# Small spacer tensors in the SBUF allocation of the hi/lo operand buffers

A Trainium2 kernel in raw Bass, reviewed for correctness before it was run.

## The reference

~~~python
import jax, jax.numpy as jnp
from jax import lax
import numpy as np
import jax
import jax.numpy as jnp
D_MODEL = 1024
BATCH = 1
SEQ = 256
DEPTH = 1
EPS = 1e-6
CONV_WIDTH = D_MODEL
CONV_K = 3
GDN_HEADS = 8
GDN_DK = 128
GDN_DV = 128
GDN_CONV_K = 4
GDN_CHUNK = 64
GDN_QK = GDN_HEADS * GDN_DK
GDN_VW = GDN_HEADS * GDN_DV
D_FF = 256 * ((8 * D_MODEL // 3 + 255) // 256)
FFN_CONV_K = 3
IN_SPLITS = (CONV_WIDTH, CONV_WIDTH, CONV_WIDTH, GDN_QK, GDN_QK, GDN_VW, GDN_VW, GDN_HEADS, GDN_HEADS, D_MODEL, D_MODEL)
IN_WIDTH = sum(IN_SPLITS)
def _split_points():
    pts, acc = [], 0
    for w in IN_SPLITS[:-1]:
        acc += w
        pts.append(acc)
    return pts
def rmsnorm(x, g):
    xf = x.astype(jnp.float32)
    y = xf * lax.rsqrt(jnp.mean(xf * xf, axis=-1, keepdims=True) + EPS)
    return (y * g.astype(jnp.float32)).astype(x.dtype)
def l2norm(x):
    return x * lax.rsqrt(jnp.sum(x * x, axis=-1, keepdims=True) + EPS)
def causal_dwconv(x, w):
    K = w.shape[0]
    S = x.shape[1]
    xp = jnp.pad(x, ((0, 0), (K - 1, 0), (0, 0)))
    return sum(xp[:, j:j + S] * w[j] for j in range(K))
def short_conv_branch(bg, cg, xv, conv_w):
    return bg * causal_dwconv(cg * xv, conv_w)
def gated_delta_rule_chunked(q, k, v, g, beta):
    Bsz, S, H, dk = q.shape
    dv = v.shape[-1]
    C = GDN_CHUNK
    N = S // C
    def chunks(t):
        return t.reshape(Bsz, N, C, H, *t.shape[3:]).swapaxes(2, 3)
    q, k, v, g, beta = (chunks(t) for t in (q, k, v, g, beta))
    G = jnp.cumsum(g, axis=-1)
    tril = jnp.tril(jnp.ones((C, C), dtype=bool))
    strict = jnp.tril(jnp.ones((C, C), dtype=bool), -1)
    decay = jnp.exp(jnp.where(tril, G[..., :, None] - G[..., None, :], -jnp.inf))
    k_beta = k * beta[..., None]
    v_beta = v * beta[..., None]
    L = jnp.where(strict, jnp.einsum('bnhid,bnhjd->bnhij', k_beta, k) * decay, 0.0)
    eye = jnp.eye(C, dtype=q.dtype)
    rhs = jnp.concatenate([v_beta, k_beta * jnp.exp(G)[..., None]], axis=-1)
    sol = lax.linalg.triangular_solve(eye + L, rhs, left_side=True, lower=True)
    u, w = sol[..., :dv], sol[..., dv:]
    A_qk = jnp.einsum('bnhid,bnhjd->bnhij', q, k) * decay
    q_dec = q * jnp.exp(G)[..., None]
    G_last = G[..., -1:]
    k_dec = k * jnp.exp(G_last - G)[..., None]
    def step(state, inp):
        q_c, k_c, u_c, w_c, A_c, gl = inp
        v_new = u_c - jnp.einsum('bhcd,bhde->bhce', w_c, state)
        o = jnp.einsum('bhcd,bhde->bhce', q_c, state) + jnp.einsum('bhij,bhje->bhie', A_c, v_new)
        state = state * jnp.exp(gl)[..., None] + jnp.einsum('bhcd,bhce->bhde', k_c, v_new)
        return state, o
    xs = tuple(jnp.moveaxis(t, 1, 0) for t in (q_dec, k_dec, u, w, A_qk, G_last))
    state0 = jnp.zeros((Bsz, H, dk, dv), dtype=q.dtype)
    _, o = lax.scan(step, state0, xs)
    return o.transpose(1, 0, 3, 2, 4).reshape(Bsz, S, H, dv)
def gdn_branch(q, k, v, z, a, b, conv_w, A_log, dt_bias, norm_g):
    Bsz, S, _ = q.shape
    dtype = q.dtype
    f32 = jnp.float32
    qkv = jax.nn.silu(causal_dwconv(jnp.concatenate([q, k, v], axis=-1), conv_w))
    q, k, v = jnp.split(qkv, [GDN_QK, 2 * GDN_QK], axis=-1)
    q = l2norm(q.reshape(Bsz, S, GDN_HEADS, GDN_DK).astype(f32)) * (GDN_DK ** -0.5)
    k = l2norm(k.reshape(Bsz, S, GDN_HEADS, GDN_DK).astype(f32))
    v = v.reshape(Bsz, S, GDN_HEADS, GDN_DV).astype(f32)
    beta = jax.nn.sigmoid(b.astype(f32))
    g = -jnp.exp(A_log.astype(f32)) * jax.nn.softplus(a.astype(f32) + dt_bias.astype(f32))
    o = gated_delta_rule_chunked(q, k, v, g, beta)
    o = o * lax.rsqrt(jnp.mean(o * o, axis=-1, keepdims=True) + EPS) * norm_g.astype(f32)
    o = o * jax.nn.silu(z.reshape(Bsz, S, GDN_HEADS, GDN_DV).astype(f32))
    return o.reshape(Bsz, S, GDN_VW).astype(dtype)
def conv_ffn(h, w_up, conv_w, w_down):
    up = causal_dwconv(h @ w_up, conv_w)
    gate, val = jnp.split(up, [D_FF], axis=-1)
    return (jax.nn.silu(gate) * val) @ w_down
def first_inputs(seed: int = 0) -> dict:
    key = jax.random.key(seed)
    ks = jax.random.split(key, 16)
    f32 = jnp.float32
    nrm = lambda k, shape, scale: jax.random.normal(k, shape, f32) * scale
    x = jax.random.normal(ks[0], (BATCH, SEQ, D_MODEL), f32)
    norm_mix_g = 1.0 + nrm(ks[1], (DEPTH, D_MODEL), 0.02)
    w_in = nrm(ks[2], (DEPTH, D_MODEL, IN_WIDTH), D_MODEL ** -0.5)
    conv_a_w = nrm(ks[3], (DEPTH, CONV_K, CONV_WIDTH), CONV_K ** -0.5)
    gdn_conv_w = nrm(ks[4], (DEPTH, GDN_CONV_K, 2 * GDN_QK + GDN_VW), GDN_CONV_K ** -0.5)
    gdn_A_log = jnp.log(jax.random.uniform(ks[5], (DEPTH, GDN_HEADS), f32, 1.0, 16.0))
    dt = jnp.exp(jax.random.uniform(ks[6], (DEPTH, GDN_HEADS), f32, np.log(1e-3), np.log(1e-1)))
    gdn_dt_bias = dt + jnp.log(-jnp.expm1(-dt))
    gdn_norm_g = 1.0 + nrm(ks[7], (DEPTH, GDN_DV), 0.02)
    w_a_out = nrm(ks[8], (DEPTH, CONV_WIDTH, D_MODEL), CONV_WIDTH ** -0.5)
    w_b_out = nrm(ks[9], (DEPTH, GDN_VW, D_MODEL), GDN_VW ** -0.5)
    w_o = nrm(ks[10], (DEPTH, D_MODEL, D_MODEL), D_MODEL ** -0.5)
    norm_ffn_g = 1.0 + nrm(ks[11], (DEPTH, D_MODEL), 0.02)
    w_up = nrm(ks[12], (DEPTH, D_MODEL, 2 * D_FF), D_MODEL ** -0.5)
    ffn_conv_w = nrm(ks[13], (DEPTH, FFN_CONV_K, 2 * D_FF), FFN_CONV_K ** -0.5)
    w_down = nrm(ks[14], (DEPTH, D_FF, D_MODEL), D_FF ** -0.5)
    norm_final_g = 1.0 + nrm(ks[15], (D_MODEL,), 0.02)
    return {"x": x, "norm_mix_g": norm_mix_g, "w_in": w_in, "conv_a_w": conv_a_w,
            "gdn_conv_w": gdn_conv_w, "gdn_A_log": gdn_A_log, "gdn_dt_bias": gdn_dt_bias,
            "gdn_norm_g": gdn_norm_g, "w_a_out": w_a_out, "w_b_out": w_b_out, "w_o": w_o,
            "norm_ffn_g": norm_ffn_g, "w_up": w_up, "ffn_conv_w": ffn_conv_w, "w_down": w_down,
            "norm_final_g": norm_final_g}
def first_block(x, norm_mix_g, w_in, conv_a_w, gdn_conv_w, gdn_A_log, gdn_dt_bias, gdn_norm_g,
              w_a_out, w_b_out, w_o, norm_ffn_g, w_up, ffn_conv_w, w_down, norm_final_g):
    pts = _split_points()
    for l in range(DEPTH):
        h = rmsnorm(x, norm_mix_g[l])
        proj = h @ w_in[l]
        bg, cg, xv, q, k, v, z, a, b, ga, gb = jnp.split(proj, pts, axis=-1)
        y_a = short_conv_branch(bg, cg, xv, conv_a_w[l]) @ w_a_out[l]
        y_b = gdn_branch(q, k, v, z, a, b, gdn_conv_w[l], gdn_A_log[l], gdn_dt_bias[l],
                         gdn_norm_g[l]) @ w_b_out[l]
        mix = jax.nn.sigmoid(ga) * y_a + jax.nn.sigmoid(gb) * y_b
        x = x + mix @ w_o[l]
        h = rmsnorm(x, norm_ffn_g[l])
        x = x + conv_ffn(h, w_up[l], ffn_conv_w[l], w_down[l])
    return rmsnorm(x, norm_final_g)
ATT_GROUPS = ((128, 1), (512, 4), (2048, 16))
ATT_HEADS_PER_GROUP = 4
ATT_HEADS = ATT_HEADS_PER_GROUP * len(ATT_GROUPS)
ATT_HEAD_DIM = 128
ATT_BLOCK = 128
ATT_W = ATT_HEADS * ATT_HEAD_DIM
ATT_OUT_W = ATT_HEADS_PER_GROUP * ATT_HEAD_DIM
RET_HEADS = 4
RET_QK_DIM = D_MODEL // RET_HEADS
RET_V_DIM = 2 * D_MODEL // RET_HEADS
RET_QK_W = RET_HEADS * RET_QK_DIM
RET_V_W = RET_HEADS * RET_V_DIM
RET_CHUNK = 128
D_FF_2 = 4 * D_MODEL
IN_SPLITS_2 = (ATT_W, ATT_W, ATT_W, RET_QK_W, RET_QK_W, RET_V_W, RET_V_W, D_MODEL, D_MODEL)
IN_W = sum(IN_SPLITS_2)
def rmsnorm_2(x, g):
    xf = x.astype(jnp.float32)
    y = xf * lax.rsqrt(jnp.mean(xf * xf, axis=-1, keepdims=True) + EPS)
    return (y * g.astype(jnp.float32)).astype(x.dtype)
def alibi_slopes(n_heads):
    return jnp.asarray(2.0 ** (-8.0 * np.arange(1, n_heads + 1, dtype=np.float32) / n_heads), dtype=jnp.float32)
def dilated_group(q, k, v, slopes, window, dilation):
    B, S, H, Dh = q.shape
    span = dilation * ATT_BLOCK
    s_pad = -(-S // span) * span
    L = s_pad // dilation
    nb = L // ATT_BLOCK
    reach = window // dilation
    def to_blocks(t):
        t = jnp.pad(t, ((0, 0), (0, s_pad - S), (0, 0), (0, 0)))
        t = t.reshape(B, L, dilation, H, Dh).transpose(0, 2, 3, 1, 4)
        return t.reshape(B, dilation, H, nb, ATT_BLOCK, Dh)
    def with_prev(t):
        prev = jnp.pad(t, ((0, 0), (0, 0), (0, 0), (1, 0), (0, 0), (0, 0)))[:, :, :, :-1]
        return jnp.concatenate([prev, t], axis=4)
    qb = to_blocks(q)
    kb = with_prev(to_blocks(k))
    vb = with_prev(to_blocks(v))
    s = jnp.einsum('brhnqd,brhnkd->brhnqk', qb, kb, preferred_element_type=jnp.float32) * (Dh ** -0.5)
    qi = jnp.arange(ATT_BLOCK)[:, None]
    kj = jnp.arange(2 * ATT_BLOCK)[None, :]
    dist = ATT_BLOCK + qi - kj
    blk = jnp.arange(nb)[:, None, None]
    valid = (dist >= 0) & (dist <= reach) & ((blk - 1) * ATT_BLOCK + kj >= 0)
    bias = -slopes[:, None, None] * (dist * dilation).astype(jnp.float32)
    s = jnp.where(valid[None, None, None], s + bias[None, None, :, None], -jnp.inf)
    m = jnp.max(s, axis=-1)
    p = jnp.exp(s - m[..., None])
    den = jnp.sum(p, axis=-1)
    o = jnp.einsum('brhnqk,brhnkd->brhnqd', p, vb.astype(jnp.float32)) / den[..., None]
    lse = m + jnp.log(den)
    o = o.reshape(B, dilation, H, L, Dh).transpose(0, 3, 1, 2, 4).reshape(B, s_pad, H, Dh)[:, :S]
    lse = lse.reshape(B, dilation, H, L).transpose(0, 3, 1, 2).reshape(B, s_pad, H)[:, :S]
    return o, lse
def retention(q, k, v):
    B, S, H, dk = q.shape
    dv = v.shape[-1]
    C = RET_CHUNK
    N = S // C
    log_g = jnp.log(1.0 - 2.0 ** (-5.0 - jnp.arange(H, dtype=jnp.float32)))
    idx = jnp.arange(C, dtype=jnp.float32)
    diff = idx[:, None] - idx[None, :]
    decay = jnp.where(diff >= 0, jnp.exp(log_g[:, None, None] * jnp.maximum(diff, 0.0)), 0.0)
    xi = jnp.exp(log_g[None, :] * (idx[:, None] + 1.0))
    zeta = jnp.exp(log_g[None, :] * (C - 1.0 - idx[:, None]))
    g_chunk = jnp.exp(log_g * C)
    qc = q.astype(jnp.float32).reshape(B, N, C, H, dk)
    kc = (k.astype(jnp.float32) * (dk ** -0.5)).reshape(B, N, C, H, dk)
    vc = v.astype(jnp.float32).reshape(B, N, C, H, dv)
    s = jnp.einsum('bnqhd,bnkhd->bnhqk', qc, kc) * decay[None, None]
    inner = jnp.einsum('bnhqk,bnkhv->bnqhv', s, vc)
    kz = kc * zeta[None, None, :, :, None]
    def step(state, xs):
        q_i, kz_i, v_i = xs
        cross = jnp.einsum('bqhd,bhdv->bqhv', q_i, state)
        state = state * g_chunk[None, :, None, None] + jnp.einsum('bkhd,bkhv->bhdv', kz_i, v_i)
        return state, cross
    state0 = jnp.zeros((B, H, dk, dv), jnp.float32)
    _, cross = lax.scan(step, state0, (qc.transpose(1, 0, 2, 3, 4), kz.transpose(1, 0, 2, 3, 4), vc.transpose(1, 0, 2, 3, 4)))
    cross = cross.transpose(1, 0, 2, 3, 4) * xi[None, None, :, :, None]
    return (inner + cross).reshape(B, S, H, dv)
def head_groupnorm(o, g, b):
    B, S, H, dv = o.shape
    mu = jnp.mean(o, axis=-1, keepdims=True)
    var = jnp.mean(jnp.square(o - mu), axis=-1, keepdims=True)
    y = ((o - mu) * lax.rsqrt(var + EPS)).reshape(B, S, H * dv)
    return y * g.astype(jnp.float32) + b.astype(jnp.float32)
def second_inputs(seed: int = 0) -> dict:
    key = jax.random.key(seed)
    ks = jax.random.split(key, 14)
    def nrm(k, shape, scale):
        return scale * jax.random.normal(k, shape, jnp.float32)
    return {
        'x': nrm(ks[0], (BATCH, SEQ, D_MODEL), 1.0),
        'norm1_g': 1.0 + nrm(ks[1], (DEPTH, D_MODEL), 0.02),
        'w_in': nrm(ks[2], (DEPTH, D_MODEL, IN_W), D_MODEL ** -0.5),
        'q_norm_g': 1.0 + nrm(ks[3], (DEPTH, ATT_HEADS, ATT_HEAD_DIM), 0.02),
        'k_norm_g': 1.0 + nrm(ks[4], (DEPTH, ATT_HEADS, ATT_HEAD_DIM), 0.02),
        'ret_gn_g': 1.0 + nrm(ks[5], (DEPTH, RET_V_W), 0.02),
        'ret_gn_b': nrm(ks[6], (DEPTH, RET_V_W), 0.02),
        'w_proj_a': nrm(ks[7], (DEPTH, ATT_OUT_W, D_MODEL), ATT_OUT_W ** -0.5),
        'w_proj_b': nrm(ks[8], (DEPTH, RET_V_W, D_MODEL), RET_V_W ** -0.5),
        'w_out': nrm(ks[9], (DEPTH, D_MODEL, D_MODEL), D_MODEL ** -0.5),
        'norm2_g': 1.0 + nrm(ks[10], (DEPTH, D_MODEL), 0.02),
        'w_up': nrm(ks[11], (DEPTH, D_MODEL, D_FF_2), D_MODEL ** -0.5),
        'w_down': nrm(ks[12], (DEPTH, D_FF_2, D_MODEL), D_FF_2 ** -0.5),
    }
def second_block(x, norm1_g, w_in, q_norm_g, k_norm_g, ret_gn_g, ret_gn_b, w_proj_a, w_proj_b, w_out, norm2_g, w_up, w_down):
    B, S, _ = x.shape
    slopes = alibi_slopes(ATT_HEADS)
    bounds = np.cumsum((0,) + IN_SPLITS_2).tolist()
    for l in range(DEPTH):
        xn = rmsnorm_2(x, norm1_g[l])
        wl = w_in[l]
        qa, ka, va, qr, kr, vr, gr, gate_a, gate_b = [xn @ wl[:, bounds[i]:bounds[i + 1]] for i in range(len(IN_SPLITS_2))]
        qa = rmsnorm_2(qa.reshape(B, S, ATT_HEADS, ATT_HEAD_DIM), q_norm_g[l])
        ka = rmsnorm_2(ka.reshape(B, S, ATT_HEADS, ATT_HEAD_DIM), k_norm_g[l])
        va = va.reshape(B, S, ATT_HEADS, ATT_HEAD_DIM)
        outs, lses = [], []
        for gi, (window, dilation) in enumerate(ATT_GROUPS):
            hs = slice(gi * ATT_HEADS_PER_GROUP, (gi + 1) * ATT_HEADS_PER_GROUP)
            o, lse = dilated_group(qa[:, :, hs], ka[:, :, hs], va[:, :, hs], slopes[hs], window, dilation)
            outs.append(o)
            lses.append(lse)
        alpha = jax.nn.softmax(jnp.stack(lses, axis=0), axis=0)
        o_a = jnp.sum(alpha[..., None] * jnp.stack(outs, axis=0), axis=0).reshape(B, S, ATT_OUT_W).astype(x.dtype)
        o_r = retention(qr.reshape(B, S, RET_HEADS, RET_QK_DIM), kr.reshape(B, S, RET_HEADS, RET_QK_DIM),
                        vr.reshape(B, S, RET_HEADS, RET_V_DIM))
        o_r = (head_groupnorm(o_r, ret_gn_g[l], ret_gn_b[l]) * jax.nn.silu(gr.astype(jnp.float32))).astype(x.dtype)
        y = jax.nn.sigmoid(gate_a) * (o_a @ w_proj_a[l]) + jax.nn.sigmoid(gate_b) * (o_r @ w_proj_b[l])
        x = x + y @ w_out[l]
        xn2 = rmsnorm_2(x, norm2_g[l])
        x = x + jnp.square(jax.nn.relu(xn2 @ w_up[l])) @ w_down[l]
    return x
def setup_inputs(seed=0):
    out = dict(first_inputs(seed))
    for name, value in second_inputs(seed + 1).items():
        if name != "x":
            out[name + "_2"] = value
    return out
def reference(
    x, norm_mix_g, w_in, conv_a_w, gdn_conv_w, gdn_A_log, gdn_dt_bias, gdn_norm_g, w_a_out,
    w_b_out, w_o, norm_ffn_g, w_up, ffn_conv_w, w_down, norm_final_g, norm1_g_2, w_in_2,
    q_norm_g_2, k_norm_g_2, ret_gn_g_2, ret_gn_b_2, w_proj_a_2, w_proj_b_2, w_out_2, norm2_g_2,
    w_up_2, w_down_2,
):
    x = first_block(
        x, norm_mix_g, w_in, conv_a_w, gdn_conv_w, gdn_A_log, gdn_dt_bias, gdn_norm_g, w_a_out,
        w_b_out, w_o, norm_ffn_g, w_up, ffn_conv_w, w_down, norm_final_g,
    )
    return second_block(
        x, norm1_g_2, w_in_2, q_norm_g_2, k_norm_g_2, ret_gn_g_2, ret_gn_b_2, w_proj_a_2,
        w_proj_b_2, w_out_2, norm2_g_2, w_up_2, w_down_2,
    )
_drawn_inputs = setup_inputs
def setup_inputs(seed=0):
    import zlib
    import numpy as np
    out = dict(_drawn_inputs(seed))
    spreads = {}
    factors = {'gdn_norm_g': 7.382,
     'norm_ffn_g': 3.359,
     'norm1_g_2': 3.732,
     'q_norm_g_2': 8.0,
     'k_norm_g_2': 8.0,
     'ret_gn_g_2': 21.916,
     'ret_gn_b_2': 21.526,
     'norm2_g_2': 11.662}
    for name, (base, spread) in spreads.items():
        noise = np.random.default_rng([zlib.crc32(name.encode()), seed]).standard_normal(out[name].shape)
        drawn = base * np.exp(spread * noise) if base else spread * noise
        out[name] = jnp.asarray(drawn.astype(out[name].dtype))
    for name, factor in factors.items():
        out[name] = (out[name] * factor).astype(out[name].dtype)
    return out
~~~

## The kernel before

This version passed the check below.

Parts that the change does not touch are left out, as marked.

~~~python
from contextlib import ExitStack
import numpy as np
import concourse.bass as bass
from concourse import mybir
ALU = mybir.AluOpType
ACT = mybir.ActivationFunctionType
AX = mybir.AxisListType
F32 = mybir.dt.float32
F32R = mybir.dt.float32r
P = 128
D = 1024
S = 256
KT = D // P
EPS = 1e-6
H1 = 8
FF1 = 2816 // P
HA, HG = 12, 4
RH = 4
BIG = 1e30
NEG = -1e30
SCALE = float(P) ** -0.5
def plan():
# ... lines 23 to 41 left out
SEQ = plan()
NB = len(SEQ)
AT = {key: n for n, key in enumerate(SEQ)}
COL1 = {"b": 0, "c": 8, "x": 16, "q": 24, "k": 32, "v": 40, "z": 48}
COL2 = {"qa": 0, "ka": 12, "va": 24, "qr": 36, "kr": 44, "vr": 52, "gr": 68, "ta": 84, "tb": 92}
def pairs(kind, j):
    two = [(k, c) for k in range(KT) for c in (2 * j, 2 * j + 1)]
    if kind in COL1:
        return "w_in", [(k, COL1[kind] + c) for k, c in two]
    if kind in ("ga", "gb"):
        return "w_gates", [(k, (0 if kind == "ga" else 8) + c) for k, c in two]
    if kind in ("wa", "wb"):
        return {"wa": "w_a_out", "wb": "w_b_out"}[kind], two
    if kind in ("wo", "w2"):
        every = [(k, c) for k in range(4) for c in range(KT)]
        every += [(k, c) for q in range(4) for k in range(4, KT) for c in (2 * q, 2 * q + 1)]
        return {"wo": "w_o", "w2": "w_out_2"}[kind], every[16 * j:16 * j + 16]
    if kind == "u1":
        return "w_up", [(k, c) for k in range(KT) for c in (j, FF1 + j)]
    if kind == "d1":
        every = [(k, c) for g in (0, 8) for q in range(4) for k in range(g, g + 8) for c in (2 * q, 2 * q + 1)]
        every += [(k, c) for c in range(KT) for k in range(16, FF1)]
        return "w_down", every[16 * j:16 * j + 16]
    if kind in COL2:
        return "w_in_2", [(k, COL2[kind] + c) for k, c in two]
    if kind == "pa":
        return "w_proj_a_2", [(k, c) for c in range(4 * j, 4 * j + 4) for k in range(4)]
    if kind == "pb":
        return "w_proj_b_2", [(8 * (j % 2) + k, 2 * (j // 2) + c) for k in range(8) for c in range(2)]
    if kind == "u2":
        return "w_up_2", two
    return "w_down_2", [(8 * (j // 4) + k, 2 * (j % 4) + c) for k in range(8) for c in range(2)]
PAR = {}
_at = 0
for _name, _n in (("g_mix", 8), ("conv_a", 24), ("conv_g", 96), ("g_ffn", 8), ("conv_f", 132), ("g_fin", 8),
                  ("g_n1", 8), ("g_q", 12), ("g_k", 12), ("gn_g", 16), ("gn_b", 16), ("g_n2", 8),
                  ("g_o", 1), ("a_log", 1), ("dt_b", 1), ("eps", 1), ("one", 1), ("ln_scale", 1),
                  ("ident", 128), ("ones", 128)):
    PAR[_name] = _at
    _at += _n
NPAR = _at
CHUNK = 64
ACCUM = ("wo", "d1", "pa", "w2", "d2")
RING = [key for key in SEQ if key[0] not in ACCUM and not (key[0] == "pb" and key[1] % 2 == 0)]
GRP = {key: g for g, key in enumerate(RING)}
EARLY = {("wo", 2): 7, ("wo", 3): 7, ("d1", 10): 3, ("w2", 2): 7, ("w2", 3): 7}
HALF = {key: i + 1 for i, key in enumerate(EARLY)}
for _j in range(0, 8, 2):
    GRP[("pb", _j)] = GRP[("pb", _j + 1)]
def schedule():
    todo = {n: [] for n in range(-1, NB)}
    def put(n, step, *a):
        todo[n].append((step, a))
    put(-1, "x0")
    put(0, "norm", 0)
    for i, kind in enumerate("kqv"):
        for j in range(4):
            n = AT[(kind, j)]
            put(n, "tap4", kind, j)
            put(n + 1, "conv4", kind, j)
            put(n + 1, "silu", kind, j)
            if kind != "v":
                if j % 2:
                    put(n + 2, "l2n", kind, j - 1)
                    put(n + 2, "l2n", kind, j)
    put(3, "ab_mm")
    put(4, "ab_gates")
    put(5, "ab_decay")
    put(7, "ab_tok")
    put(8, "ab_cum")
    for h in range(0, H1, 2):
        n = 10 + h // 2
        for i in (h, h + 1):
            put(n, "rows", i)
        for i in (h, h + 1):
            put(n + 2, "kk", i)
    for b in range(4):
        put(15 + b, "tok", b)
    put(17, "lev0")
    put(18, "lev0t")
    for l in range(5):
        put(19 + l, "level", l)
    put(24, "uw")
    put(25, "state", 0)
    put(26, "wstate", 1)
    put(27, "state", 1)
    put(28, "wstate", 2)
    put(29, "state", 2)
    put(29, "o", 0)
    put(30, "wstate", 3)
    put(31, "o", 1)
    for q in range(4):
        put(31 + q // 2, "osq", q)
        put(33 + q // 2, "onorm", q)
    for j in range(4):
        n = AT[("x", j)]
        put(n, "gatec", j)
        put(n + 1, "mixc", j)
        put(AT[("ga", j)], "sig", "ga", j)
        n = AT[("gb", j)]
        put(n + 1, "sig", "gb", j)
    for j in range(4):
        n = AT[("z", j)]
        put(n, "zg", j)
        put(AT[("wb", j)], "mix", j)
        put(AT[("wo", 2 + j // 2)], "res1", j)
    put(AT[("wb", 0)], "xres")
    put(AT[("wo", 3)] + 1, "norm", 1)
    for j in range(FF1):
        n = AT[("u1", j)]
        put(n, "conv3", j)
        put(n + 1, "ffn1", j)
    for step, q, j in (("res2", 0, 8), ("sum2", 0, 8), ("res2", 1, 9), ("res2", 2, 10), ("sum2", 1, 10), ("res2", 3, 10),
                       ("sum2", 2, 10), ("sum2", 3, 10)):
        put(AT[("d1", j)], step, q)
    put(AT[("d1", 10)] + 1, "norm", 2)
    for kind in ("qa", "ka"):
        for j in range(6):
            n = AT[(kind, j)]
            put(n, "sqh", kind, j)
            put(n + 1, "rmsh", kind, j)
    put(AT[("ka", 0)], "x2")
    put(AT[("qa", 1)], "rtok")
    n = AT[("kr", 0)]
    for i in range(10):
        if i < 8:
            put(n + i, "att_s", i)
        if 1 <= i < 9:
            put(n + i, "att_t", i - 1)
        if i >= 2:
            put(n + i, "att_o", i - 2)
    n = AT[("vr", 2)]
    for h in range(RH):
        put(n + h, "ret_s", h)
    for i in range(8):
        put(AT[("gr", i)] + 1, "silur", i)
    n = AT[("gr", 3)]
    for i in range(10):
        if i < 8:
            put(n + i, "ret_o", i)
        if i >= 2:
            put(n + i, "ret_x", i - 2)
        if 1 <= i < 9:
            put(n + i, "ret_t", i - 1)
    for kind in ("ta", "tb"):
        for j in range(4):
            put(AT[(kind, j)], "sig", kind, j)
    put(AT[("pa", 1)], "ma")
    for j in range(4):
        put(AT[("pb", 2 * j + 1)], "mix2", j)
        put(AT[("w2", 2 + j // 2)], "res3", j)
    put(AT[("w2", 3)] + 1, "norm", 3)
    for j in range(16):
        put(AT[("u2", j)], "ffn2", j)
    for q in range(4):
        put(AT[("d2", 12 + q)], "res4", q)
    return todo
TODO = schedule()
URGENT = {n for n, (kind, j) in enumerate(SEQ) if kind in ("wb", "wo", "w2") or (kind == "d1" and j > 7)} | {
    0, AT[("wo", 3)] + 1, AT[("d1", 10)] + 1, AT[("w2", 3)] + 1}
POOL_LOW = {AT[("wo", 2)] + 3, AT[("w2", 2)] + 3, 13, 15}
ORDER = [item for n in range(-1, NB) for item in TODO[n]]
OWN = {"gatec": ("x",), "conv3": ("u1",)}
SIG = {a: i for i, a in enumerate([o[1] for o in ORDER if o[0] == "sig"])}
SILU = {a: i for i, a in enumerate([o[1] for o in ORDER if o[0] == "silu"])}
CONV, TAPS = {}, {}
_n = 0
for _step, _a in ORDER:
    if _step in ("tap4", "gatec", "conv3"):
        _a = OWN.get(_step, ()) + _a
        CONV[_a] = len(CONV)
        _n += 6 if _step == "tap4" else 4
        TAPS[_a] = _n
CONV_KEY = {i: a for a, i in CONV.items()}
HEADN = {a: i for i, (_, a) in enumerate([o for o in ORDER if o[0] in ("l2n", "onorm", "rmsh")])}
SEMS = """
ab abT aba abh abl abv abw am ao as at bag bs bst cum cv cx dec dr dt eg ev f1 f1h f2 f2h fp fq2 fs g2 g2z g3
gc gg gs gtok h h0 half hln hsum kb kk kn lt m2 m20 m2h ma mask mc md mm ms ms0 mx mx0 mxh nl nm nsum o oa oah oc
og ogh on onr or orh out pa_ par pb_ pc pe pn pt qd qk r1 r2 r3 raw0 raw1 rawh rb rd res4 rg ri rl ro row rr rs rsp rt rtT
rtk rtp ry s0 sc sel sg silu sp sq sq0 sqh sqp sqr sr ss ss0 ssa st t0 t0c tap tb tk tok tsa uw uwp vn wh wh0 wl wl0 ws x0 x0h
x1 x1h x2 x3 x3h xT xTb xb xbh xres ya yah zp zs
""".split()
def program(nc, wts, par_d, x_d, abw_d, sums_d, mask_d, sel_d, md_d, dr_d, out_d):
    with ExitStack() as ctx:
        def sb(name, shape, dt=F32, own=None):
            return (own or ctx).enter_context(nc.sbuf_tensor(name, shape, dt))
        sem = {name: ctx.enter_context(nc.semaphore("s_" + name)) for name in SEMS}
        raw = sb("raw", [P, 2, 16, P])
        wh = sb("wh", [P, 3, 16, P], F32R)
        wl = sb("wl", [P, 3, 16, P], F32R)
        xT = sb("xT", [P, KT, S])
        par = sb("par", [P, NPAR])
        rb, rfin, lnt = sb("rb", [P, S]), sb("rfin", [P, S]), sb("lnt", [P, S])
        y = [sb(f"y{i}", [P, 2, S]) for i in range(2)]
        acc = [sb(f"acc{i}", [P, 2, S]) for i in range(2)]
        e = [sb(f"e{i}", [P, 2, S]) for i in range(2)]
        t2 = [sb(f"t2{i}", [P, 2, S]) for i in range(2)]
        sq = [sb(f"sq{i}", [P, 2, S]) for i in range(2)]
        onesr = sb("onesr", [P, P], F32R)
        ss = [sb(f"ss{i}", [P, 2, S]) for i in range(2)]
        small = sb("small", [P, 64])
        rtok = sb("rtok", [P, 2])
        Yh, Yl = sb("Yh", [P, KT, S], F32R), sb("Yl", [P, KT, S], F32R)
        with ExitStack() as own:
            Xh, Xl = sb("Xh", [P, KT, S], F32R, own), sb("Xl", [P, KT, S], F32R, own)
        xf = sb("xf", [P, 4096])
        dr = xf[:, 2048:3072].rearrange("p (h i) -> p h i", h=4)
        md = xf[:, 3072:3840].rearrange("p (g i) -> p g i", g=3)
        ST = [xf[:, a:a + 384] for a in (0, 384, 1024, 1408)]
        with ExitStack() as own:
            ga_ = sb("gdn", [P, 8, KT, S], F32, own)
        with ExitStack() as own:
            sb("below", [P, 4, KT, S], F32, own)
            abh, abl = sb("abh", [P, KT, 64], F32R, own), sb("abl", [P, KT, 64], F32R, own)
        with ExitStack() as own:
            Zh, Zl = sb("Zh", [P, KT, S], F32R, own), sb("Zl", [P, KT, S], F32R, own)
        sc = sb("mix2", [P, 16384])
        with ExitStack() as own:
            cg, bg = sb("cg", [P, 2, S], F32, own), sb("bg", [P, 2, S], F32, own)
            G2, abt = sb("G2", [64, S], F32, own), sb("abt", [64, 3, S], F32, own)
        Oh, Ol = sb("Oh", [P, 4, S], F32R), sb("Ol", [P, 4, S], F32R)
        def full(i):
            return ga_[:, i]
        def tiles(i):
            return ga_[:, i].rearrange("p h (t m) -> p h t m", t=2)
        qn, kn, vv, kb, qd, DT, LT, AQ = (full(i) for i in range(8))
        SI, KD, VB, TI, KBE, U, WT, OT = (tiles(0), tiles(1), tiles(2), tiles(3), tiles(5), tiles(6), tiles(3), full(5))
        sgb, xres = full(0), full(3)
        hist = [ga_[:, 0, 0:4].rearrange("p a (b m) -> p (a b) m", b=2),
                ga_[:, 0, 4:8].rearrange("p a (b m) -> p (a b) m", b=2),
                ga_[:, 2, 0:4].rearrange("p a (b m) -> p (a b) m", b=2)]
        dec = ga_[:, 2, 4:8].rearrange("p a (b m) -> p (a b) m", b=2)
        m1 = xT
        sel = xT[:, 0:4].rearrange("p a (b m) -> p (a b) m", b=2)
        sums = xT[:, 5:8].rearrange("p a (b m) -> p (a b) m", b=2)[:, 0:5]
        negm, tri, blk, cm = sums[:, 0], sums[:, 1], sums[:, 2], (sums[:, 3], sums[:, 4])
        mask = xT[:, 0:3].rearrange("p a (b m) -> p (a b) m", b=2)
        abw = ga_[:, 5, 0:2].rearrange("p a (b m) -> p (a b) m", b=4)
        atn = sb("atn", [P, 2, 4])
        bst, bag, rsd = sb("bst", [P, 2, 6]), sb("bag", [P, 2, 2]), sb("rsd", [P, 2, 2])
        G3 = xT[0:8, 4]
        den = xT[0:64, 4]
        gtok = sb("gtok", [P, 2, 40])
        TS = sb("TS", [P, 5, H1, 2])
        egl = sb("egl", [P, 4, H1])
        Gs = sb("Gs", [P, 64])
        def part(kb_, n, **kw):
            return sc[:, 256 * kb_:256 * (kb_ + n)].rearrange("p (a i) -> p a i", **kw)
        att_s = [part(3 * i, 3, a=3) for i in range(2)]
        att_p = [part(6 + 3 * i, 3, a=6) for i in range(2)]
        qr, qa, ka, kr = part(12, 8, a=8), part(20, 12, a=12), part(32, 12, a=12), part(56, 8, a=8)
        va = part(44, 12, a=2)
        vr = part(20, 16, a=2)
        gr = part(36, 16, a=16)
        ta = part(52, 8, a=8)
        def tb(j):
            return part(60 + 2 * j, 2, a=2) if j < 2 else part(12 + 2 * j, 2, a=2)
        psS = [ctx.enter_context(nc.psum_tensor(f"psS{i}", [P, 2, S], F32)) for i in range(2)]
        psA = [ctx.enter_context(nc.psum_tensor(f"psA{i}", [P, 2, S], F32)) for i in range(6)]
        def flat(b):
            return psA[b][:].rearrange("p a b -> p (a b)")
        def quad(b):
            return psA[b][:].rearrange("p a (c m) -> p (a c) m", m=P)
        def pcol(name, i=0, lo=0, hi=P):
            return par[lo:hi, PAR[name] + i:PAR[name] + i + 1]
        ident = par[:, PAR["ident"]:PAR["ident"] + P]
        ones = par[:, PAR["ones"]:PAR["ones"] + P]
        gg = small[:, 0:8]
        def two(ap):
            return ap.unsqueeze(1).broadcast_to([P, 2, S])
        def f32(ap):
            return ap.bitcast(F32)
        def ring(key):
            return psS[GRP[key] % 2]
        def pair(t, j):
            return t[:, 2 * j:2 * j + 2]
        GDST = {"ta": lambda j: pair(ta, j), "tb": tb, "gb": lambda j: pair(sgb, j)}
        QK = {"qa": qa, "ka": ka}
        QKV = {"q": qn, "k": kn, "v": vv}
        YKINDS = ("k", "q", "v", "x", "ga", "gb", "z", "u1", "gr", "ta", "tb")
        def yk(key):
            return y[AT[key] % 2]
        def hbank(i):
            return psA[2 + i % 2] if i < 8 else psA[i % 2]
        block = ctx.enter_context(nc.Block())
        @block.sync
        def _(sp):
            sp.dma_start(par[:], par_d).then_inc(sem["par"], 16)
            sp.dma_start(xT[:, 0:4], x_d[:, 0:4]).then_inc(sem["xT"], 16)
            sp.dma_start(raw[:, 0, 0:8], wts[0][:, 0:8]).then_inc(sem["rawh"], 16)
            sp.dma_start(xT[:, 4:8], x_d[:, 4:8]).then_inc(sem["xTb"], 16)
            sp.dma_start(raw[:, 0, 8:16], wts[0][:, 8:16]).then_inc(sem["raw0"], 16)
            def load(n):
                if n >= 2:
                    sp.wait_ge(sem["wl"], n - 1)
                sp.dma_start(raw[:, n % 2], wts[n]).then_inc(sem[f"raw{n % 2}"], 16)
            load(1)
            sp.dma_start(abw, abw_d).then_inc(sem["abw"], 16)
            for n in range(2, NB):
                load(n)
                if n == 3:
                    sp.wait_ge(sem["ss"], 1)
                    sp.wait_ge(sem["x0"], KT)
                    sp.dma_start(sel, sel_d).then_inc(sem["sel"], 16)
                    sp.dma_start(sums, sums_d).then_inc(sem["gc"], 16)
                if n == AT[("x", 2)]:
                    sp.wait_ge(sem["row"], 8)
                    sp.dma_start(mask, mask_d).then_inc(sem["mask"], 16)
                if n == AT[("wb", 2)]:
                    sp.wait_ge(sem["vn"], 6)
                    sp.dma_start(xres, x_d).then_inc(sem["xres"], 16)
                if n == AT[("ka", 0)]:
                    sp.wait_ge(sem["mm"], AT[("d1", 10)] + 1)
                    sp.dma_start(xf[:, 2048:3072], dr_d).then_inc(sem["dr"], 16)
                    sp.dma_start(xf[:, 3072:3840], md_d).then_inc(sem["md"], 16)
            for q in range(4):
                sp.wait_ge(sem["res4"], q + 1)
                sp.dma_start(pair(out_d, q), pair(xT, q)).then_inc(sem["out"], 16)
            sp.wait_ge(sem["out"], 64)
        @block.tensor
        def _(pe):
            OPER = {}
            for kind in COL1:
                OPER[kind] = (Xh, Xl, "x0", lambda k: k + 1)
            OPER["ga"] = OPER["gb"] = OPER["x"]
            OPER["wa"] = (Yh, Yl, "ya", lambda k: k // 2 + 1)
            OPER["wb"] = (Yh, Yl, "og", lambda k: k // 2 + 1)
            OPER["wo"] = (Xh, Xl, "mx", lambda k: k // 2 + 1)
            OPER["u1"] = (Yh, Yl, "x1", lambda k: k + 1)
            for kind in COL2:
                OPER[kind] = (Yh, Yl, "xb", lambda k: k + 1)
            OPER["w2"] = (Yh, Yl, "m2", lambda k: k // 2 + 1)
            OPER["u2"] = (Xh, Xl, "x3", lambda k: k + 1)
            def operand(kind, k):
                if kind == "d1":
                    h, l = ((Xh, Xl), (Zh, Zl), (Xh, Xl))[k // 8]
                    return h, l, k % 8, "f1", k + 1
                if kind == "d2":
                    h, l = ((Yh, Yl), (Zh, Zl))[k // 8 % 2]
                    return h, l, k % 8, "f2", k // 2 + 1
                if kind == "pa":
                    return Oh, Ol, k, "oa", 8
                if kind == "pb":
                    h, l = ((Zh, Zl), (Xh, Xl))[k // 8]
                    return h, l, k % 8, "or", 2 * (k // 4) + 2
                h, l, s, v = OPER[kind]
                return h, l, k, s, v(k)
            def stream(n):
                kind, j = SEQ[n]
                beside = [(step, a + part) for step, a in TODO[n - 1] if step in steps
                          for part in (((b,) for b in range(8)) if step == "level" else ((),))]
                at = [16 * (i + 1) // (len(beside) + 1) for i in range(len(beside))]
                if beside and beside[0][0] == "norm":
                    at[0] = 7
                if n:
                    pe.wait_ge(sem["wl"], n + 1)
                else:
                    pe.wait_ge(sem["wl0"], 1)
                key = (kind, j)
                fresh = True
                if key in RING or kind == "pb":
                    fresh = not (kind == "pb" and j % 2)
                    if fresh and GRP[key] >= 2:
                        pe.wait_ge(sem["ev"], GRP[key] - 1)
                if kind == "pa":
                    pe.wait_ge(sem["rt"], 8)
                if j == 0 and kind in ("wo", "d1", "w2", "d2"):
                    pe.wait_ge(*{"wo": (sem["og"], 4), "d1": (sem["r1"], 4), "w2": (sem["ma"], 4),
                                 "d2": (sem["r3"], 4)}[kind])
                _, prs = pairs(kind, j)
                seen = set()
                begun = set()
                for p, (k, c) in enumerate(prs):
                    for (step, a), place in zip(beside, at):
                        if place == p:
                            steps[step](*a)
                    if n == 0 and p == 8:
                        pe.wait_ge(sem["wl"], 1)
                    h, l, kk_, s, v = operand(kind, k)
                    if k not in seen:
                        pe.wait_ge(sem[s], v)
                        seen.add(k)
                    if kind in ("va", "vr"):
                        if p % 2:
                            continue
                        w = [t[:, n % 3].rearrange("p a b -> p (a b)")[:, p * P:(p + 2) * P] for t in (wh, wl)]
                        for t in range(2):
                            o = ring(key)[:, t]
                            for i, (a, b) in enumerate(((h, w[0]), (l, w[0]), (h, w[1]))):
                                mm = pe.matmul(o, a[:, kk_, t * P:(t + 1) * P], b,
                                               start=(p == 0 and t == 0 and i == 0), stop=(p == 14 and i == 2),
                                               skip_group_check=True)
                        continue
                    if kind in ACCUM:
                        bank, half = psA[c // 2], c % 2
                    else:
                        bank, half = ring(key), p % 2
                    first = k == 0 and c % 2 == 0 if kind in ACCUM else fresh and p == 0
                    last = {"wo": k == KT - 1, "d1": k == FF1 - 1, "w2": k == KT - 1, "d2": k == 31, "pa": k == 3,
                            "pb": j % 2 == 1 and p >= 14}.get(kind, p >= 14)
                    for i, (a, b) in enumerate(((wh, h), (wh, l), (wl, h))):
                        mm = pe.matmul(bank[:, half], a[:, n % 3, p, :], b[:, kk_, :], start=(first and i == 0),
                                       stop=(last and i == 2), skip_group_check=True)
                    if EARLY.get((kind, j)) == p:
                        mm.then_inc(sem["half"], 1)
                mm.then_inc(sem["mm"], 1)
            def norm(i):
                pe.wait_ge(sem["ss"], i + 1)
                if i:
                    pe.wait_ge(sem["rb"], i)
                for g in range(2 if i == 2 else 1):
                    for half in range(2):
                        mm = pe.matmul(psA[5][:, g], ones, ss[g][:, half], start=(half == 0), stop=(half == 1),
                                       skip_group_check=True)
                mm.then_inc(sem["nsum"], 1)
            def ab_mm():
# ... lines 458 to 1493 left out
def kernel(**inputs):
# ... lines 1495 to 1532 left out
    for name, v in arrays.items():
        arrays[name] = np.ascontiguousarray(v)
        args.append(nc.dram_tensor("in_" + name, v.shape, F32, kind="ExternalInput").ap())
    args.append(nc.dram_tensor("out", (P, KT, S), F32, kind="ExternalOutput").ap())
# ... lines 1537 to 1541 left out
~~~

## The change

The change inserts 64-byte spacer tensors in front of the split operand pairs `Yh, Yl`, `Xh, Xl` and `Zh, Zl`. The pairs then no longer start directly at the end of the tensor allocated before them. No instruction, schedule entry or semaphore is altered. The buffers keep their shapes and dtypes, and the spacers themselves are never read or written.

~~~diff
--- before.py
+++ after.py
@@ -240,9 +240,11 @@
         onesr = sb("onesr", [P, P], F32R)
         ss = [sb(f"ss{i}", [P, 2, S]) for i in range(2)]
         small = sb("small", [P, 64])
         rtok = sb("rtok", [P, 2])
+        sb("aside_y", [P, 16])
         Yh, Yl = sb("Yh", [P, KT, S], F32R), sb("Yl", [P, KT, S], F32R)
+        sb("aside_x", [P, 16])
         with ExitStack() as own:
             Xh, Xl = sb("Xh", [P, KT, S], F32R, own), sb("Xl", [P, KT, S], F32R, own)
         xf = sb("xf", [P, 4096])
         dr = xf[:, 2048:3072].rearrange("p (h i) -> p h i", h=4)
@@ -253,8 +255,9 @@
         with ExitStack() as own:
             sb("below", [P, 4, KT, S], F32, own)
             abh, abl = sb("abh", [P, KT, 64], F32R, own), sb("abl", [P, KT, 64], F32R, own)
         with ExitStack() as own:
+            sb("aside_z", [P, 16], F32, own)
             Zh, Zl = sb("Zh", [P, KT, S], F32R, own), sb("Zl", [P, KT, S], F32R, own)
         sc = sb("mix2", [P, 16384])
         with ExitStack() as own:
             cg, bg = sb("cg", [P, 2, S], F32, own), sb("bg", [P, 2, S], F32, own)
~~~

## The check

The check is the build for the chip, then a run in the instruction-level simulator with its race detector on. The run must end, and the outputs must be finite and agree with the reference within bounds. The ways it can end:

A. it passes
B. a data race: two accesses to the same memory (SBUF, PSUM or DRAM) that nothing orders, a PSUM bank conflict among them
C. a semaphore race: a wait that different increments can meet, or an increment or clear that is not ordered with a wait and can change what the wait sees
D. deadlock or hang: instructions wait on each other for ever, whether the build finds the cycle, the simulator stops, or the run times out
E. NaN or inf turns up in an output or on the way
F. wrong values: finite, but they differ from the reference by more than the check allows
G. a read of memory that was never written or still holds another tile's data, or an access out of bounds
H. the build refuses the kernel: no space, an operand or instruction that the hardware rules do not allow, or a check of the builder such as low-precision accumulation
I. the chip stops the program with an error

## The review, before the run

The change touches only addresses. What matters is the address map, because this kernel overlays tensors by closing an `ExitStack` and allocating again.

**Space.** Per partition the old total is about 212,224 bytes, plus small padding:
- raw 16,384, wh and wl 49,152, xT 8,192, par 2,440
- rb/rfin/lnt 3,072, and the y/acc/e/t2/sq pairs 20,480
- onesr, ss, small and rtok 4,872
- Y 16,384, xf 16,384, mix2 65,536, Oh/Ol 8,192, and about 1.1 KiB at the end

`aside_y` and `aside_x` stay allocated and add 128 bytes. The Trainium skill's SBUF page gives about 208 KiB usable, which is 212,992 bytes, so the build should still fit. `aside_z` is released with its stack.

**Yh/Yl.** They only move by 64 bytes, and nothing is overlaid on them. Safe.

**Xh/Xl and xf.** `aside_x` sits outside the `with`, so `Xh, Xl` and `xf` move together. `dr`, `md` and `ST` keep their place relative to `Xh, Xl`. Safe.

**abh/abl and the GDN views.** `ga_`, the `below` block and `sc` still share one base. Safe.

**Zh/Zl.** This place deserves the least trust. `sb("aside_z", [P, 16], F32, own)` is inside the stack, so it moves Z but not `sc` or `ga_`.
- Before, Z covered `sc` floats 0..4095, exactly parts 0 to 15.
- Now Z covers floats 16..4111.
- `Zl[:, 7, 240:256]` therefore occupies the first 16 floats of part 16, which is also the start of GDN slot 2.

Users of those 16 floats:
- `vv`, `VB` and `hist[2]` (slot 2) are finished before `ffn1` first writes Z. The chain through `og`, `wb`, `wo` and `u1` orders them. Safe.
- `qr[:, 4, 0:16]` is written after `d1` has read Z. `ret_s` appears to be its last reader, since `ST` holds 384 score columns per head. `ret_o` 3 and `ret_t` 3 follow on the PE before Z is rewritten. Safe.
- `tb(2)` is `part(12 + 2 * j, 2, a=2)` with j=2, so part 16. `tb(2)[:, 0, 0:16]` is now the same memory as `Zl[:, 7, 240:256]`.

**Lifetimes of that pair.** For `pb`, `operand` returns `((Zh, Zl), (Xh, Xl))[k // 8]`. Tiles k=0..7 of retention are in Z and are read by pb 0, 2, 4 and 6. k=7 is head 1; its tokens 240..255 come from retention item 3, whose `ret_x` is at `AT[("gr", 3)] + 5`. `tb(2)` is written by `sig` at `AT[("tb", 2)]` and is needed until `("pb", 5)`. Both must be live at once, whatever `plan()` says.

The layout suggests gr, ta, tb, pa, pb. The sigmoid then lands on Zl after retention filled it and before pb 0 reads k=7.

**Size of the damage.** A residual near 0.01 is replaced by a sigmoid near 0.5. The product `(wh, l)` adds about 0.5·√128·2048^-0.5 ≈ 0.12 to every output channel of `w_proj_b` for the last 16 tokens. This passes through `w_out`, the norm with its factor 11.662, and a squared ReLU. Relative errors of some tenths of a percent are far above what a three-product split aims at. All values stay finite.

**Race or wrong values.** Zl is written several blocks before `tb(2)`. The PE reads k=7 four blocks after `("tb", 2)`. In between, `pe.wait_ge(sem["wl"], n + 1)` and the `ev` wait tie the PE to the splitting and evicting engines. If `sig` ends on an engine in that chain, the overwrite is ordered and only the values are wrong. If it ends on GpSimd with only `mix2` waiting, the write and the PE read are unordered and the detector speaks first. That code is not shown.

**Semaphores, banks, initialisation.** Counts, PSUM use and instruction order are unchanged. Every byte of Z is still written before it is read, and the spacers are never read.

A 3%, B 33%, C 1%, D 1%, E 1%, F 57%, G 2%, H 2%, I 0%.

Forecast: F.

## The result

The version read memory that it had not written, or went out of bounds.

~~~text
RuntimeError: Attempt to read data for sbuf tensor Zl (id: 42) accessed memory that's potentially conflicting with
  - mix2 (line 227, 
~~~

## The repair

A later version passed the same check. Against the failing version:

~~~diff
--- before.py
+++ after.py
@@ -250,19 +250,18 @@
         dr = xf[:, 2048:3072].rearrange("p (h i) -> p h i", h=4)
         md = xf[:, 3072:3840].rearrange("p (g i) -> p g i", g=3)
         ST = [xf[:, a:a + 384] for a in (0, 384, 1024, 1408)]
         with ExitStack() as own:
             ga_ = sb("gdn", [P, 8, KT, S], F32, own)
         with ExitStack() as own:
             sb("below", [P, 4, KT, S], F32, own)
             abh, abl = sb("abh", [P, KT, 64], F32R, own), sb("abl", [P, KT, 64], F32R, own)
         with ExitStack() as own:
-            sb("aside_z", [P, 16], F32, own)
             Zh, Zl = sb("Zh", [P, KT, S], F32R, own), sb("Zl", [P, KT, S], F32R, own)
         sc = sb("mix2", [P, 16384])
         with ExitStack() as own:
             cg, bg = sb("cg", [P, 2, S], F32, own), sb("bg", [P, 2, S], F32, own)
             G2, abt = sb("G2", [64, S], F32, own), sb("abt", [64, 3, S], F32, own)
         Oh, Ol = sb("Oh", [P, 4, S], F32R), sb("Ol", [P, 4, S], F32R)
         def full(i):
             return ga_[:, i]
         def tiles(i):
~~~

## Why

**The fault.** It is the line `sb("aside_z", [P, 16], F32, own)`. It sits inside the `with ExitStack() as own:` that holds `Zh, Zl`. When that stack closes, its space is given back, and `sc = sb("mix2", [P, 16384])` starts at the base where `aside_z` started. So the spacer moves `Zh, Zl` but not `mix2`, and the two are overlaid on purpose.

**The arithmetic**, in floats from the base of `mix2`:
- `Zh` and `Zl` are 8 × 256 = 2048 floats each. Before the change they filled 0..2047 and 2048..4095, exactly parts 0 to 15 of `part(kb_, n)`, which steps 256 floats.
- With 16 floats in front they fill 16..2063 and 2064..4111.
- Part 16 starts at 256 × 16 = 4096. `Zl[:, 7, 240:256]` is therefore 4096..4111, the first 16 floats of part 16.
- `tb(2)` is `part(12 + 2 * j, 2, a=2)` with j = 2, so part 16. `qr[:, 4]` lies there as well.

**The events.** The message reports a read of `Zl` that met bytes belonging to `mix2`, so `mix2` wrote them after `Zl` did. In the printed code, one write through `mix2` can touch these floats while retention output is held in Z: the sigmoid that `put(AT[(kind, j)], "sig", kind, j)` schedules for `("tb", 2)`, stored by way of `GDST`. The write of `qr` comes before retention fills Z. If Z had been written last over live `qr` or `tb(2)`, the refused read would have been one of `mix2`.

By the printed code, the reader is the `pb` stream. `operand` picks its pair by `((Zh, Zl), (Xh, Xl))[k // 8]`, and the product `(wh, l)` reads all 256 columns of `Zl` at k = 7. That happens at p = 14 and 15 of an even `pb` entry.

**The repair.** It deletes the one `aside_z` line and nothing else. Z ends at float 4095 again, the last float before part 16, so `Zl` and `tb(2)` share no byte. That cures the fault rather than silencing the check. The intended sharing of parts 0 to 15 stays as it was when the kernel first passed.

`aside_y` and `aside_x` are still in the passing version, so they have nothing to do with the failure. `Yh, Yl` are not overlaid with anything, and `aside_x` moves `Xh, Xl` and `xf` together.

**Not settled.**
- The tool text is cut after `line 227`. Counting back from the hunk header (line 240 is `onesr`), line 227 is the `return` of the helper `sb`. It names where `mix2` was allocated, not the instruction that wrote it.
- The bodies of `plan()`, `sig` and the retention steps are left out, so the engine of the write and the exact `pb` entry are not shown. Entry 0 is the first if all `tb` blocks come before it.
- The identification of `tb(2)` comes from the printed layout and schedule. The message does not name it.

## On a chip

By the code, yes: the same bytes would hold sigmoid values where the matmul expects the low residual of the last 16 tokens of tile 7, which gives finite wrong results. This rests on the addresses and the order that the message implies; no chip run is shown.

## The review in hindsight

The review named the cause: `tb(2)[:, 0, 0:16]` on `Zl[:, 7, 240:256]`, with the `pb` read after the sigmoid. The step that decided it was comparing the new range of Z, floats 16..4111, with every `part` user of the 16 floats gained.

It then chose F and gave G 2%. The step that went wrong is the weight put on "Every byte of Z is still written before it is read". The sentence is true, but it asks only whether a byte was ever written, which is one half of G. It does not ask whether the last write before the read went through the same tensor, although the review had just argued that it went through `mix2`.

A simulator that tracks which tensor owns a byte stops at that read, before any output can be compared. G covers memory that still holds another tile's data, so the overwrite already found belonged there. The later estimate of about 0.12 per channel concerned a stage that the run never reached.

B at 33% was a fair reserve, because the engine that runs `sig` is not printed.

## What to carry to other kernels

When tensors are overlaid by releasing and allocating again, a spacer inside one overlay moves that tensor against the others. List the exact element range before and after, and check every view that touches an element gained, whether it starts there or runs across it. Where one SBUF tensor's write lands on another's live bytes and is ordered before a matmul reads them, expect this simulator to refuse the read by ownership before values are compared. A spacer placed where all overlaid tensors shift together, as `aside_x` is, did no harm here.
